# A change to a kernel

A Trainium2 kernel in Tile. Each change is traced through the code before it is run; then its result is given, and at the end why.

## The inputs

From the reference program:

~~~python
D_MODEL = 1024
BATCH = 1
SEQ = 512
DEPTH = 2
CHUNK = 64
Q_BLOCK = 128
N_MIXERS = 2
MEM_LEN = 256
MEM_WIDTH = D_MODEL // 4
MEM_HEADS = 4
MEM_HEAD_DIM = MEM_WIDTH // MEM_HEADS
TOKEN_WIDTH = D_MODEL - MEM_WIDTH
MIX_WIDTH = TOKEN_WIDTH + MEM_WIDTH
DIFF_HEAD_DIM = 64
DIFF_HEADS = TOKEN_WIDTH // (2 * DIFF_HEAD_DIM)
DIFF_PROJ = 3 * TOKEN_WIDTH + MEM_WIDTH
GLA_HEADS = 4
GLA_V_DIM = TOKEN_WIDTH // GLA_HEADS
GLA_K_DIM = GLA_V_DIM // 2
GLA_GATE_RANK = 16
GLA_GATE_TAU = 16.0
GLA_PROJ = 2 * GLA_HEADS * GLA_K_DIM + 2 * TOKEN_WIDTH + GLA_GATE_RANK + MEM_WIDTH
REL_BUCKETS = 32
REL_MAX_DIST = 128
D_FF = ((8 * D_MODEL // 3 + 127) // 128) * 128
CONV_WIDTH = 3
EPS = 1e-6
N_DIFF_LAYERS = (DEPTH + N_MIXERS - 1) // N_MIXERS
N_GLA_LAYERS = DEPTH // N_MIXERS
kernel_name = 'hybrid_diffattn_gla_memxattn_convffn'
_drawn_inputs = setup_inputs
def setup_inputs(seed: int = 0) -> dict:
    key = jax.random.key(seed)
    ks = jax.random.split(key, 21)
    f32 = jnp.float32
    def nrm(k, shape, scale):
        return jax.random.normal(k, shape, f32) * scale
    def gain(k, shape):
        return 1.0 + 0.05 * jax.random.normal(k, shape, f32)
    return {
        'x': nrm(ks[0], (BATCH, SEQ, D_MODEL), 1.0),
        'mem': nrm(ks[1], (BATCH, MEM_LEN, D_MODEL), 1.0),
        'rel_bias': nrm(ks[2], (REL_BUCKETS, DIFF_HEADS), 0.5),
        'attn_norm': gain(ks[3], (DEPTH, D_MODEL)),
        'ffn_norm': gain(ks[4], (DEPTH, D_MODEL)),
        'mem_norm': gain(ks[5], (DEPTH, D_MODEL)),
        'w_in_diff': nrm(ks[6], (N_DIFF_LAYERS, D_MODEL, DIFF_PROJ), D_MODEL ** -0.5),
        'diff_qk_norm': gain(ks[7], (N_DIFF_LAYERS, 2, DIFF_HEAD_DIM)),
        'diff_lambda': nrm(ks[8], (N_DIFF_LAYERS, 4, DIFF_HEAD_DIM), 0.1),
        'diff_out_norm': gain(ks[9], (N_DIFF_LAYERS, 2 * DIFF_HEAD_DIM)),
        'w_in_gla': nrm(ks[10], (N_GLA_LAYERS, D_MODEL, GLA_PROJ), D_MODEL ** -0.5),
        'gla_gate_w': nrm(ks[11], (N_GLA_LAYERS, GLA_GATE_RANK, GLA_HEADS * GLA_K_DIM), GLA_GATE_RANK ** -0.5),
        'gla_gate_b': nrm(ks[12], (N_GLA_LAYERS, GLA_HEADS * GLA_K_DIM), 0.1),
        'gla_out_norm': gain(ks[13], (N_GLA_LAYERS, GLA_V_DIM)),
        'w_mem_kv': nrm(ks[14], (DEPTH, D_MODEL, 2 * MEM_WIDTH), D_MODEL ** -0.5),
        'mem_qk_norm': gain(ks[15], (DEPTH, 2, MEM_HEAD_DIM)),
        'w_out': nrm(ks[16], (DEPTH, MIX_WIDTH, D_MODEL), MIX_WIDTH ** -0.5),
        'w_up': nrm(ks[17], (DEPTH, D_MODEL, 2 * D_FF), D_MODEL ** -0.5),
        'conv_w': nrm(ks[18], (DEPTH, CONV_WIDTH, 2 * D_FF), CONV_WIDTH ** -0.5),
        'conv_b': nrm(ks[19], (DEPTH, 2 * D_FF), 0.02),
        'w_down': nrm(ks[20], (DEPTH, D_FF, D_MODEL), D_FF ** -0.5),
    }
def setup_inputs(seed=0):
    import zlib
    import numpy as np
    out = dict(_drawn_inputs(seed))
    spreads = {}
    factors = {'mem_norm': 8.0,
     'gla_gate_b': 3.493,
     'gla_out_norm': 12.316,
     'mem_qk_norm': 8.0,
     'conv_b': 2.956}
    for name, (base, spread) in spreads.items():
        noise = np.random.default_rng([zlib.crc32(name.encode()), seed]).standard_normal(out[name].shape)
        drawn = base * np.exp(spread * noise) if base else spread * noise
        out[name] = __import__('jax').numpy.asarray(drawn.astype(out[name].dtype))
    for name, factor in factors.items():
        out[name] = (out[name] * factor).astype(out[name].dtype)
    return out
~~~

## The kernel

This version passes the check below. Parts that the changes do not touch are left out, as marked.

~~~python
import math
from bisect import bisect
from collections import deque
from contextlib import ExitStack
from itertools import cycle
import concourse.bass as bass
import concourse.tile as tile
from concourse import mybir
from concourse._compat import with_exitstack
F32 = mybir.dt.float32
F32R = mybir.dt.float32r
I32 = mybir.dt.int32
AF = mybir.ActivationFunctionType
ALU = mybir.AluOpType
AX = mybir.AxisListType
PSUM = bass.MemoryType.PSUM
DRAM = bass.MemoryType.DRAM
D = 1024
S = 512
KT = D // 128
NB = S // 128
MEM = 256
DFF = 2816
NJ = 2 * DFF // 128
EPS = 1e-6
LAM_INIT = 0.8 - 0.6 * math.exp(-0.3 * 0)
WTILE = 1024
HALVES = (6, 5)
XS = 36
WB = 6
STEPS, FILL = (8, 16), (4.65, 1.95, 1.8)
TOGETHER = (((0, 2), (0, 0)), ((0, 3),), ((0, 1), (1, 1)), ((1, 2), (1, 0)), ((1, 3),))
NT = 3 * len(TOGETHER)
PREPARE, FINISH = {4: 2, 5: 3, 9: 4, 10: 5}, {6: 0, 8: 1, 11: 2, 13: 3, 16: 4}
MLOGITS = {4: 0, 5: 1, 6: 2, 7: 3}
K8 = tuple(range(KT))
C4 = tuple(range(4))
PASS = ([[(c, (0, 1, 6, 7, 2)) for c in C4], [(c, (3, 4, 5)) for c in C4]],
        [[(c, (0, 1, 2, 6, 7)) for c in (0, 1, 2)] + [(3, (0, 1, 2))],
         [(c, (3, 4, 5)) for c in (0, 1, 2)] + [(3, (6, 7, 3, 4, 5))]])
def _pieces():
    plan = []
    def piece(key, name, i, ks, *ranges):
        plan.append((key, name, i, ks, ranges))
    for l in range(2):
        if l == 0:
            w = "w_in_diff"
            piece(("qk", 0), w, 0, K8, (0, 256), (768, 1024))
            piece(("vm", 0), w, 0, K8, (1536, 1792), (2304, 2560))
            piece(("qk", 1), w, 0, K8, (256, 512), (1024, 1280))
            piece(("kv", 0), "w_mem_kv", 0, K8, (0, 512))
            piece(("v", 1), w, 0, K8, (1792, 2304))
            piece(("qk", 2), w, 0, K8, (512, 768), (1280, 1536))
            piece(("kv", 1), "w_mem_kv", 1, K8, (0, 512))
        else:
            w = "w_in_gla"
            piece(("gm", 1), w, 0, K8, (2304, 2576))
            for c in range(5):
                piece(("g", c), w, 0, K8, (512 * c, min(512 * c + 512, 2304)))
        for i, part in enumerate(PASS[l]):
            for c, ks in part:
                piece(("o", l, i, c), "w_out", l, ks, (256 * c, 256 * c + 256))
        base = 0
        for nq in HALVES:
            for q in range(base, base + nq):
                piece(("ua", l, q), "w_up", l, K8, (256 * q, 256 * q + 256))
                piece(("ug", l, q), "w_up", l, K8, (DFF + 256 * q, DFF + 256 * q + 256))
            for c in range(4):
                piece(("dn", l, base, c), "w_down", l, tuple(range(2 * base, 2 * base + 2 * nq)),
                      (256 * c, 256 * c + 256))
            base += nq
    return plan
def _blocks():
    out = []
    for key, name, i, ks, ranges in _pieces():
        w = sum(b - a for a, b in ranges)
        step = WTILE // w
        out.append([(name, i, ks[j:j + step], ranges, w) for j in range(0, len(ks), step)])
    return out
class Filler:
    def __init__(self):
        self.q = deque()
        self.credit = 0.0
    def add(self, cost, fn):
        self.q.append((cost, fn))
    def mark(self, name):
        self.q.append((0.0, name))
    def _pop(self):
        cost, fn = self.q.popleft()
        if isinstance(fn, str):
            return fn
        fn()
        self.credit -= cost
        return None
    def fill(self, us):
        self.credit = min(self.credit, 0.0) + us
        while self.q and (self.credit > 0 or isinstance(self.q[0][1], str)):
            self._pop()
    def need(self, name):
        if any(fn == name for _, fn in self.q):
            credit = self.credit
            while self._pop() != name:
                pass
            self.credit = credit
    def flush(self):
        while self.q:
            self._pop()
        self.credit = 0.0
@with_exitstack
def trunk(ctx, tc, head_d, x_t, mem_t, wpack, cols_a_d, cols_d, conv_d, gate_d, rel_bias, diff_lambda, consts, onehot, out):
    nc = tc.nc
    mm = nc.tensor.matmul
    V, A, G = nc.vector, nc.scalar, nc.gpsimd
    perm = ctx.enter_context(tc.tile_pool(name="perm", bufs=1))
    xs = ctx.enter_context(tc.tile_pool(name="xs", bufs=1))
    wp = ctx.enter_context(tc.tile_pool(name="wp", bufs=2))
    cp = ctx.enter_context(tc.tile_pool(name="cp", bufs=4))
    ps = ctx.enter_context(tc.tile_pool(name="ps", bufs=2, space=PSUM))
    dr = ctx.enter_context(tc.tile_pool(name="dr", bufs=1, space=DRAM))
    ctx.enter_context(tc.manual_schedule(engines={mybir.EngineType.PE}))
    def bank(tag):
        return ps.tile([128, 512], F32, name=f"ps_{tag}", tag=tag)
    def xtile():
        return xs.tile([128, S], F32, name="xt", tag="xs", bufs=XS)
    def split_tiles(pool=None, tag="xs", bufs=XS):
        pool = pool or xs
        return (pool.tile([128, S], F32R, name=tag + "h", tag=tag, bufs=bufs),
                pool.tile([128, S], F32R, name=tag + "l", tag=tag, bufs=bufs))
    def small(name, bufs=None):
        return cp.tile([128, 16], F32, name=name, tag=name, bufs=bufs)
    def blk(b, w=128):
        return slice(w * b, w * b + w)
    C = perm.tile([128, 512], F32, name="C")
    ident = C[:, 0:128]
    MP, MF = C[:, 128:256].bitcast(I32), C[:, 256:384].bitcast(I32)
    ones = C[:, 384:512]
    eps = perm.tile([128, 1], F32, name="eps")
    V.memset(eps, EPS)
    def transpose(dst, src):
        n = src.shape[0]
        nc.tensor.transpose(dst, src, ident[:n, :n])
    def tables(name):
        tc.keep_in_program_order(A.preload_act_table_set(name))
    def newton(v, y, t):
        V.tensor_mul(t, y, y)
        V.scalar_tensor_tensor(t, t, -0.5, v, op0=ALU.mult, op1=ALU.mult)
        V.scalar_tensor_tensor(y, t, 1.5, y, op0=ALU.add, op1=ALU.mult)
    def rsqrt(src, n, inv, on_dve=False, y=None):
        v, t = small("rs_v")[:, :n], small("rs_t")[:, :n]
        y = small("rs_y")[:, :n] if y is None else y
        V.tensor_scalar(v, src, inv, EPS, op0=ALU.mult, op1=ALU.add)
        if on_dve:
            V.tensor_scalar(t.bitcast(I32), v.bitcast(I32), 1, None, op0=ALU.logical_shift_right)
            V.tensor_scalar(y.bitcast(I32), t.bitcast(I32), -1.0, 1597463007.0, op0=ALU.mult, op1=ALU.add)
            newton(v, y, t)
            newton(v, y, t)
        else:
            A.activation(y, src, AF.Ln, scale=inv, bias=eps)
            A.activation(y, y, AF.Exp, scale=-0.5)
        newton(v, y, t)
        return y
    plan, blocks, made = _pieces(), _blocks(), []
    at = [0]
    def split_weights(c, raw, hi, lo, pin=()):
        ins = A.copy(hi[:, c], raw[:, c]), V.tensor_sub(lo[:, c], raw[:, c], hi[:, c].bitcast(F32))
        for i in pin:
            tc.keep_in_program_order(ins[i])
    def raw_tile():
        return wp.tile([128, WTILE], F32, name="raw", tag="raw", bufs=3)
    def load_raw(raw, n):
        nc.sync.dma_start(raw[:, :n], wpack[at[0], :, :n])
        at[0] += 1
        return raw
    order = [(i, len(b[2]), b[4]) for i, piece in enumerate(blocks) for b in piece]
    first_of = [sum(len(q) for q in blocks[:i]) for i in range(len(blocks) + 1)]
    done, raw_q = [0], deque()
    def ahead():
        while len(raw_q) < 3 and done[0] + len(raw_q) < len(order):
            _, n, w = order[done[0] + len(raw_q)]
            raw_q.append(load_raw(raw_tile(), n * w))
    def make_block(raws=None, pin=()):
        i, n, w = order[done[0]]
        if raws is None:
            ahead()
            raw = raw_q.popleft()
        else:
            raw = raws.pop(0)
        done[0] += 1
        while len(made) <= i:
            made.append([])
        hi, lo = (wp.tile([128, WTILE], F32R, name=t, tag=t, bufs=WB) for t in ("whi", "wlo"))
        split_weights(slice(0, n * w), raw, hi, lo, (0,) if i == 2 else pin)
        made[i] += [(hi[:, blk(j, w)], lo[:, blk(j, w)]) for j in range(n)]
        if raws is None:
            ahead()
    used = [0]
    def weights(key, by_block=False):
        i = used[0]
        assert plan[i][0] == key, (plan[i][0], key)
        limit = first_of[i] + WB if by_block else first_of[min(i + 2, len(plan))]
        while done[0] < min(max(limit, first_of[i + 1]), len(order)):
            make_block()
        used[0] += 1
        parts, made[i] = made[i], None
        return parts
    def freed(i, k):
        if k in [sum(len(b[2]) for b in blocks[i][:j + 1]) - 1 for j in range(len(blocks[i]))] and done[0] < len(order):
            make_block(pin=(0, 1))
    def split(hi, lo, src, gain):
        A.activation(hi, src, AF.Copy, scale=gain)
        V.scalar_tensor_tensor(lo, src, gain, hi.bitcast(F32), op0=ALU.mult, op1=ALU.subtract)
    F = Filler()
    def gemm(sh, sl, nb, key, w, evac, hook=None):
        got, open_ = [], {}
        piece = [q[0] for q in plan].index(key)
        def unit(b, k0, k1):
            if not got:
                got.extend(weights(key, True))
            if k0 == 0:
                open_[b] = bank("mm")[:, :w]
            p = open_[b]
            for k in range(k0, k1):
                hi, lo = got[k]
                mm(p, sh[k][:, blk(b)], hi, start=k == 0, stop=False)
                mm(p, sh[k][:, blk(b)], lo, start=False, stop=False)
                mm(p, sl[k][:, blk(b)], hi, start=False, stop=k == KT - 1)
                if b == nb - 1:
                    freed(piece, k)
            if k1 == KT:
                if hook is not None and b == 0:
                    hook()
                evac(b, open_.pop(b))
        for b in range(nb):
            for k in range(0, KT, 2):
                F.add(6 * w / 2370.0, lambda b=b, k=k: unit(b, k, k + 2))
    def product(p, parts, n, pairs, ids=None):
        ids = range(len(parts)) if ids is None else ids
        first, last = (ids[0], ids[-1]) if len(ids) == len(parts) else (0, len(parts) - 1)
        for i in ids:
            (hi, lo), (bh, bl) = parts[i], pairs[i]
            mm(p, hi[:, blk(n)], bh, start=i == first, stop=False)
            mm(p, hi[:, blk(n)], bl, start=False, stop=False)
            mm(p, lo[:, blk(n)], bh, start=False, stop=i == last)
    xT = [None] * KT
    xh, xl = [None] * KT, [None] * KT
    xres = dr.tile([KT, 128, S], F32, name="xres")
    bias_d = dr.tile([6, 640], F32, name="bias_d")
    cols_a = perm.tile([128, 32], F32, name="cols_a")
    cols = perm.tile([128, 26], F32, name="cols")
    cv = [perm.tile([128, 4, NJ], F32, name=f"cv{l}") for l in range(2)]
    nlam = perm.tile([128, 1], F32, name="nlam")
    kmT = [None, perm.tile([128, 2, MEM], F32, name="kmT1")]
    vm = [None, perm.tile([128, 2, MEM], F32, name="vm1")]
    r_x = perm.tile([128, 3, 4], F32, name="r_x")
    r_mem = perm.tile([128, 2], F32, name="r_mem")
    def col(i, t=cols):
        return t[:, i:i + 1]
# ... lines 258 to 265 left out
    def group_norm(pool, y, nb, ng, d, on_dve=False):
        ss = small("ss")
        for b in range(0, nb, 2):
            sq = xtile()[:, :2 * ng * d]
            A.activation(sq, y[:, b:b + 2].rearrange("p b n -> p (b n)"), AF.Square)
            V.reduce_sum(ss[:, b * ng:(b + 2) * ng], sq.rearrange("p (g d) -> p g d", d=d), axis=AX.X)
        r = rsqrt(ss[:, :nb * ng], nb * ng, 1.0 / d, on_dve)
        yv = y.rearrange("p b (g d) -> p (b g) d", d=d)
        V.tensor_mul(yv, yv, r.unsqueeze(2).to_broadcast([128, nb * ng, d]))
    def bias_rows(rb, oh, bs):
        for c in (slice(0, 512), slice(512, 640)):
            n = c.stop - c.start
            p = bank("lg")
            mm(p[:6, :n], rb, oh[:, c], start=True, stop=True)
            V.tensor_copy(bs[c.start // 512], p[:6, :n])
    def lam(lv, lp):
        l2 = small("l2", 1)[:, :2]
        lv4 = lv.rearrange("p (a c b) -> p a c b", a=2, c=2)
        V.tensor_mul(lp, lv4[:, :, 0], lv4[:, :, 1])
        V.reduce_sum(l2, lp, axis=AX.X)
        A.activation(l2, l2, AF.Exp)
        V.scalar_tensor_tensor(nlam, l2[:, 1:2], -LAM_INIT, l2[:, 0:1], op0=ALU.add, op1=ALU.subtract)
# ... lines 288 to 290 left out
    def squares(src, acc):
        sq = xtile()
        A.activation(sq, src, AF.Square)
        if acc[0] is not None:
            V.tensor_add(sq, sq, acc[0])
        acc[0] = sq
    def token_rsqrt(tag, sq, nb, y, on_dve=False):
        p = bank(tag)
        for b in range(nb):
            mm(p[:, b:b + 1], sq[:, blk(b)], ones[:, 0:1], start=True, stop=True)
        return rsqrt(p[:, :nb], nb, 1.0 / D, on_dve, y=y)
    def small_vectors():
        for c in (c_dq, c_mq(0), c_mq(1)):
            V.tensor_scalar_mul(c, c, 0.125)
        V.tensor_scalar_mul(c_do, c_do, 1.0 - LAM_INIT)
        for t in range(3):
            V.tensor_scalar_mul(c_go(t), c_go(t), 0.5)
        lam(lv, xtile()[:, 0:128].rearrange("p (a b) -> p a b", a=2))
    E = mybir.EngineType
    load = nc.sync.dma_start
    with tc.tile_pool(name="ini", bufs=1) as ip, tc.manual_schedule(engines={E.Activation, E.DVE, E.Pool, E.SP}):
        idle = ip.tile([128, 512], F32, name="idle")
        rb = ip.tile([32, 6], F32, name="rb")
        oh = ip.tile([32, 640], F32, name="oh")
        bs = xtile()[:6], xtile()[:6, :128]
        lv = xtile()[:, :256]
        G.memset(idle, 0.0)
        p = bank("tp")
        for n in (512, 320):
            mm(p[:, :n], idle[:, 0:128], idle[:, :n], start=True, stop=True)
        raws = [ip.tile([128, WTILE], F32, name=f"raw{i}") for i in range(4)]
        for t in (blk(0, S // 2), blk(1, S // 2)):
            A.dma_start(raws[0][:, t], wpack[0, :, t])
        head = ip.tile([128, 32 + S], F32, name="head")
# ... lines 325 to 342 left out
        def operands(k):
            if k % 2 == 0:
                split_w[0] = [wp.tile([128, WTILE], F32R, name=n, tag=n, bufs=WB) for n in ("whi", "wlo")]
# ... lines 346 to 348 left out
            if k == 0:
# ... lines 350 to 352 left out
                for t in (blk(0, S // 2), blk(1, S // 2)):
                    split(xh[0][:, t], xl[0][:, t], xT[0][:, t], col(0, head))
            else:
                split(xh[k], xl[k], xT[k], col(k, head))
                split_weights(c, raws[k // 2], hi, lo)
# ... lines 358 to 393 left out
    def mem_squares():
        for i in range(4):
            squares(memT[i], mem_acc)
        sq = mem_acc[0]
        V.tensor_add(sq[:, 0:256], sq[:, 0:256], sq[:, 256:512])
    def mem_kv(l):
        hs, ls = [None] * KT, [None] * KT
        km = [None]
        def operands(ks=range(KT)):
            if l == 0:
                mem_squares()
            if km[0] is None:
                km[0] = xtile().rearrange("p (b n) -> p b n", b=2)
            for k in ks:
                if k % 2 == 0:
                    mh, ml = split_tiles()
                c = blk(k % 2, 256)
                hs[k], ls[k] = mh[:, c], ml[:, c]
                split(hs[k], ls[k], memT[k // 2][:, c], c_mem(l, k))
        def ev(b, p):
            A.activation(km[0][:, b], p[:, :256], AF.Copy, scale=r_mem[:, b:b + 1])
            A.activation(vm[l][:, b], p[:, 256:], AF.Copy, scale=r_mem[:, b:b + 1])
        def keys(tag="lg"):
            F.need(f"kv{l}")
            p = bank(tag)
            for hp in range(2):
                for b in range(2):
                    transpose(p[:, 256 * hp + 128 * b:256 * hp + 128 * b + 128], km[0][:, b, blk(hp)])
            A.activation(kmT[l].rearrange("p a b -> p (a b)"), p, AF.Copy, scale=c_mk(l))
        gemm(hs, ls, 2, ("kv", l), 512, ev,
             (lambda: token_rsqrt("lg", mem_acc[0], 2, r_mem)) if l == 0 else None)
        F.add(0.0, lambda: group_norm(None, km[0], 2, 4, 64))
        F.mark(f"kv{l}")
        return operands, keys
    class MemAttn:
        def __init__(self, pool, l, qm, mix, on_dve):
            self.pool, self.l, self.qm, self.mix, self.on_dve = pool, l, qm, mix, on_dve
            self.live = {}
        def norm(self):
            group_norm(self.pool, self.qm, NB, 4, 64, self.on_dve)
        def queries(self):
            self.qT = [xtile() for _ in range(2)]
            for hp in range(2):
                p = bank("tp")
                for b in range(NB):
                    transpose(p[:, blk(b)], self.qm[:, b, blk(hp)])
                A.activation(self.qT[hp], p, AF.Copy, scale=c_mq(self.l))
        def logits(self, *blocks):
            banks = [(bank(tag), bank(tag)) for _, tag in zip(blocks, ("lg", "sm"))]
            for b, pl in zip(blocks, banks):
                for hp in range(2):
                    for j in range(2):
                        hh = blk(j, 64)
                        mm(pl[j][:, blk(hp, 256)], self.qT[hp][hh, blk(b)], kmT[self.l][hh, hp], start=True, stop=True)
            for b, pl in zip(blocks, banks):
                self.softmax(b, pl)
# ... lines 450 to 463 left out
        def turn(self, u):
            pe = self.live[u]
            pt = bank("tp")
            for t in range(4):
                transpose(pt[:, blk(t)], pe[:, blk(t)])
            pT = xtile()
            (V.tensor_copy if self.l or u % 2 == 0 else A.copy)(pT, pt)
            self.live[u] = pT
        def values(self, pair):
            if pair == 0:
                for hp in range(2):
                    self.mix[6 + hp] = split_tiles() if self.l else split_tiles(self.pool, "mx", 4)
            po = bank("sm")
            for b in range(2):
                pT = [self.live.pop(2 * (2 * pair + b) + j) for j in range(2)]
                for hp in range(2):
                    for kb in range(2):
                        for j in range(2):
                            mm(po[blk(j, 64), blk(2 * hp + b)], vm[self.l][:, kb, blk(2 * hp + j, 64)],
                               pT[j][:, blk(2 * hp + kb)], start=kb == 0, stop=kb == 1)
            for hp in range(2):
                mh, ml = self.mix[6 + hp]
                split(mh[:, blk(pair, 256)], ml[:, blk(pair, 256)], po[:, blk(hp, 256)], 1.0)
    def diff_layer(pool, mix, acc):
        r = r_x[:, 0]
        qm = pool.tile([128, NB, MEM], F32, name="qm", bufs=1)
        kmT[0] = pool.tile([128, 2, MEM], F32, name="kmT0", bufs=1)
        vm[0] = pool.tile([128, 2, MEM], F32, name="vm0", bufs=1)
        v0 = pool.tile([128, NB, 256], F32, name="v0", bufs=1)
        v12 = pool.tile([128, NB, 512], F32, name="v12", bufs=1)
        vs = [v0, v12[:, :, 0:256], v12[:, :, 256:512]]
        qk = {}
        def halves(d0, d1):
            def ev(b, p):
                A.activation(d0[:, b], p[:, :256], AF.Copy, scale=r[:, b:b + 1])
                A.activation(d1[:, b], p[:, 256:], AF.Copy, scale=r[:, b:b + 1])
            return ev
        def project_qk(pr):
            qk[pr] = (pool.tile([128, NB, 256], F32, name="qs", bufs=1),
                      pool.tile([128, NB, 256], F32, name="ks", bufs=1))
            gemm(xh, xl, NB, ("qk", pr), 512, halves(*qk[pr]))
            F.mark(f"qk{pr}")
        heads, pairs = {}, {}
        def norms(pr, i):
            F.need(f"qk{pr}")
            group_norm(pool, qk[pr][i], NB, 4, 64)
        def prepare(h):
            pr, j = divmod(h, 2)
            t2 = []
            for src, g, nm in zip(qk[pr], (c_dq, c_dk), ("qT", "kT")):
                dst = pool.tile([128, S], F32, name=nm, bufs=3)
                p = bank("tp")
                for b in range(NB):
                    transpose(p[:, blk(b)], src[:, b, blk(j)])
                A.activation(dst, p, AF.Copy, scale=g)
                t2.append(dst)
            if j == 0:
                pairs[pr] = dict(s2=small("smd").rearrange("p (m b) -> p m b", b=8), nm=small("nmd"), rc=small("rcd"))
            heads[h] = dict(q=t2[0], k=t2[1], v=vs[pr], j=j, left=NB)
        live = {}
        def members(t):
            pr, s = divmod(t, len(TOGETHER))
            out, at = [], 0
            for j, i in TOGETHER[s]:
                out.append((2 * pr + j, i, 4 * j + i, at))
                at += 128 * (i + 1)
            return pr, out, at
        def bias(h):
            bt = heads[h]["bt"] = pool.tile([128, S], F32, name="bt", bufs=2)
            src = bass.AP(tensor=bias_d.tensor, offset=bias_d[h].offset + 1, ap=[[1, 128], [1, 512]])
            nc.sync.dma_start(bt, src)
            G.memset(bt[0:64, 0:64], -1e30)
        def logits(t):
            pr, group, _ = members(t)
            P = pairs[pr]
            s2, nm, rc = P["s2"], P["nm"], P["rc"]
            for h, _, _, _ in group:
                if "bt" not in heads[h]:
                    bias(h)
            pls = bank("lg"), bank("lg")
            for h, i, _, at in group:
                nk = 128 * (i + 1)
                cuts = (0, nk) if i == 0 else (0, nk // 2, nk)
                for k0, k1 in zip(cuts, cuts[1:]):
                    for m in range(2):
                        hh = blk(m, 64)
                        mm(pls[m][:, at + k0:at + k1], heads[h]["q"][hh, blk(i)], heads[h]["k"][hh, k0:k1],
                           start=True, stop=True)
            e = xtile(), xtile()
            for m in range(2):
                for h, i, g, at in group:
                    c = slice(at, at + 128 * (i + 1))
                    n1 = nm[:, 8 * m + g:8 * m + g + 1]
                    V.tensor_tensor_reduce(
                        out=e[m][:, c], in0=pls[m][:, c], in1=heads[h]["bt"][:, 127 + 128 * i::-1], scale=-1.0,
                        scalar=1e38, op0=ALU.add, op1=ALU.min, accum_out=n1)
                    A.activation(e[m][:, c], e[m][:, c], AF.Exp, scale=-1.0, bias=n1,
                                 accum_out=s2[:, m, g:g + 1])
            ids = sorted(g for _, _, g, _ in group)
            step = max(ids[-1] - ids[0], 1)
            b, lr = slice(ids[0], ids[-1] + 1, step), slice(8 + ids[0], 9 + ids[-1], step)
            V.reciprocal(rc[:, b], s2[:, 1, b])
            V.scalar_tensor_tensor(rc[:, lr], rc[:, b], nlam, s2[:, 0, b], op0=ALU.mult, op1=ALU.mult)
            for _, i, g, at in group:
                c = slice(at, at + 128 * (i + 1))
                V.scalar_tensor_tensor(e[1][:, c], e[1][:, c], rc[:, 8 + g:9 + g], e[0][:, c],
                                       op0=ALU.mult, op1=ALU.add)
            live[t] = e[1]
        def turn(t):
            _, _, n = members(t)
            pt = bank("tp")
            for c in range(0, n, 128):
                transpose(pt[:, c:c + 128], live[t][:, c:c + 128])
            wT = xtile()
            A.copy(wT[:, :n], pt[:, :n])
            live[t] = wT
        def values(t):
            pr, group, _ = members(t)
            wT = live.pop(t)
            for h, i, _, at in group:
                H = heads[h]
                if "po" not in H:
                    F.need(f"v{pr}")
                    H["po"] = bank("sm")
                for kb in range(i + 1):
                    mm(H["po"][:, blk(i)], wT[:, at + 128 * kb:at + 128 * kb + 128], H["v"][:, kb, blk(H["j"])],
                       start=kb == 0, stop=kb == i)
                H["left"] -= 1
                if H["left"] == 0:
                    output(h, pairs[pr]["s2"][:, 0, 4 * H["j"]:4 * H["j"] + NB])
        def output(h, s0):
            po = heads[h]["po"]
            rs, ss, sq = small("rs0")[:, :NB], small("ss")[:, :NB], xtile()
            V.reciprocal(rs, s0)
            for b in range(NB):
                A.activation(sq[:, blk(b)], po[:, blk(b)], AF.Square, scale=rs[:, b:b + 1], accum_out=ss[:, b:b + 1])
            V.tensor_mul(rs, rs, rsqrt(ss, NB, 1.0 / 128))
            o = heads[h]["o"] = pool.tile([128, NB, 128], F32, name="o", bufs=2)
            V.tensor_mul(o, po.rearrange("p (b d) -> p b d", d=128), rs.unsqueeze(2).to_broadcast([128, NB, 128]))
        def finish(h):
            p = bank("tp")
            for b in range(NB):
                transpose(p[:, blk(b)], heads[h]["o"][:, b])
            mh, ml = split_tiles()
            split(mh, ml, p, c_do)
            mix[h] = (mh, ml)
        qk[0] = (pool.tile([128, NB, 256], F32, name="qs", bufs=1),
                 pool.tile([128, NB, 256], F32, name="ks", bufs=1))
        ev = halves(*qk[0])
        for b in range(NB):
            ev(b, first[b])
        norms(0, 0)
        norms(0, 1)
        gemm(xh, xl, NB, ("vm", 0), 512, halves(v0, qm))
        F.mark("v0")
        F.fill(18.0)
        prepare(0)
        F.fill(1.2)
        prepare(1)
        ma = MemAttn(pool, 0, qm, mix, False)
        for t in range(NT + 3):
            if t == 0:
                project_qk(1)
                ops0, keys0 = mem_kv(0)
                gemm(xh, xl, NB, ("v", 1), 512, lambda b, p: A.activation(
                    v12[:, b], p, AF.Copy, scale=r[:, b:b + 1]))
                F.mark("v1")
                project_qk(2)
            if t == 2:
                ops0()
                ma.norm()
            if t == 6:
                ops1, keys1 = mem_kv(1)
            if t in (7, 8):
                ops1((2, 3) if t == 7 else (6, 7))
            if t == 14:
                keys1()
            if t == 10:
                load_x(x_t)
                out_proj(0, mix, 0, None)
            if t == 16:
                rest = out_proj(0, mix, 1, acc, 5)
            f = FILL[bisect(STEPS, t)]
            new = t - 1 in PREPARE
            if t < NT and not new:
                logits(t)
            if 0 <= t - 2 < NT:
                values(t - 2)
            if t < NT and new:
                logits(t)
            if t in FINISH:
                finish(FINISH[t])
            F.fill(f)
            if 0 <= t - 1 < NT:
                turn(t - 1)
            if t == 4:
                keys0("tp")
            if t - 1 in MLOGITS:
                ma.turn(2 * MLOGITS[t - 1])
            if t in (7, 10):
                ma.values(t // 10)
            if t in MLOGITS:
                ma.logits(MLOGITS[t])
            if t == NT + 2:
                F.flush()
            if t == 8:
                F.need("qk2")
                norms(2, 1)
            F.fill(f / 2)
            if t in PREPARE:
                prepare(PREPARE[t])
            if t == 3:
                norms(1, 0)
                norms(1, 1)
            if t == 7:
                norms(2, 0)
            if t in (6, 7):
                ops1((0, 1) if t == 6 else (4, 5))
            F.fill(f / 2)
            if t - 1 in MLOGITS:
                ma.turn(2 * MLOGITS[t - 1] + 1)
            if t == 3:
                ma.queries()
            if t == NT + 2:
                finish(5)
        rest()
        F.flush()
    def gla_layer(pool, mix, acc):
        r = r_x[:, 2]
        qm = pool.tile([128, NB, MEM], F32, name="qm", bufs=1)
        q = pool.tile([128, NB, 384], F32, name="q", bufs=1)
        k = pool.tile([128, NB, 384], F32, name="k", bufs=1)
        v = pool.tile([128, NB, 768], F32, name="gv", bufs=1)
        rr = pool.tile([128, NB, 768], F32, name="rr", bufs=1)
        gl = pool.tile([128, NB, 16], F32, name="gl", bufs=1)
        gl3, gw3 = split_tiles()
        gl3, gw3 = gl3[:96], gw3[:96, :384]
        rq, rh = small("rq", 2), small("rh", 1)
        def scales():
            token_rsqrt("sm", acc[0], NB, r_x[:, 2], True)
            V.tensor_scalar_mul(rq[:, :NB], r, 96.0 ** -0.5)
            V.tensor_scalar_mul(rh[:, :NB], r, 0.5)
        def copy(dst, src, b, sc=r):
            A.activation(dst, src, AF.Copy, scale=sc[:, b:b + 1])
        def ev_gl(b, p):
            copy(gl[:, b], p[:, :16], b)
            copy(qm[:, b], p[:, 16:], b)
        def ev_r(b, p, off, w):
            th = xtile()[:, :w]
            d = rr[:, b, off:off + w]
            A.activation(th, p, AF.Tanh, scale=rh[:, b:b + 1])
            copy(d, p, b)
            V.scalar_tensor_tensor(d, th, 1.0, d, op0=ALU.add, op1=ALU.mult)
        def ev0(b, p):
            copy(q[:, b], p[:, :384], b, rq)
            copy(k[:, b, :128], p[:, 384:], b)
        def ev1(b, p):
            copy(k[:, b, 128:], p[:, :256], b)
            copy(v[:, b, :256], p[:, 256:], b)
        gemm(xh, xl, NB, ("gm", 1), 272, ev_gl, scales)
        F.flush()
        gemm(xh, xl, NB, ("g", 0), 512, ev0)
        gemm(xh, xl, NB, ("g", 1), 512, ev1)
        F.mark("qk")
        gemm(xh, xl, NB, ("g", 2), 512, lambda b, p: copy(v[:, b, 256:], p, b))
        F.mark("v")
        gemm(xh, xl, NB, ("g", 3), 512, lambda b, p: ev_r(b, p, 0, 512))
        F.mark("r0")
        gemm(xh, xl, NB, ("g", 4), 256, lambda b, p: ev_r(b, p, 512, 256))
        F.mark("r1")
        ma = MemAttn(pool, 1, qm, mix, True)
        G.memset(gl3.bitcast(F32), 1.0)
        G.memset(gl3[32:64].bitcast(F32), 0.0)
        gw = xtile()[:96, :384]
        G.memset(gw, 0.0)
        for b in range(3):
            load(gw[32 * b:32 * b + 17], gate_d)
        A.copy(gw3, gw)
        V.tensor_sub(gw3[64:96], gw[64:96], gw3[64:96].bitcast(F32))
        F.fill(1.0)
        p = bank("tp")
        for b in range(NB):
            transpose(p[:16, blk(b)], gl[:, b])
        A.copy(gl3[0:16], p[:16])
        A.copy(gl3[64:80], p[:16])
        V.tensor_sub(gl3[32:48], p[:16], gl3[0:16].bitcast(F32))
        ma.norm()
        F.fill(2.0)
        keep = xtile()[:96]
        G.memset(keep, 1.0)
        G.memset(keep.rearrange("p (c n) -> p c n", n=64)[:, :, 0:1], 0.0)
        sums = []
        for h in range(4):
            pz = bank(("lg", "sm")[h % 2])
            mm(pz[:96], gw3[:, blk(h, 96)], gl3, start=True, stop=True)
            t, la = xtile()[:96], xtile()[:96]
            A.activation(t, pz[:96], AF.Abs)
            A.activation(t, t, AF.Exp, scale=-1.0)
            A.activation(t, t, AF.Ln, bias=1.0)
            V.scalar_tensor_tensor(la, pz[:96], 0.0, t, op0=ALU.min, op1=ALU.subtract)
            sums.append(pool.tile([96, S], F32, name=f"gs{h}", bufs=1))
            V.tensor_tensor_scan(sums[h], keep, la, 0.0, op0=ALU.mult, op1=ALU.add)
            F.fill(1.5)
            if h == 1:
                ma.queries()
        tables("exp_and_others")
        F.fill(2.5)
        for t, f in enumerate((5.0, 4.0, 3.5, 5.0, 4.0, 2.5)):
            if t % 3:
                for j in range(2):
                    ma.turn(4 * (t // 3) + 2 * (t % 3 - 1) + j)
            else:
                if t == 3:
                    ma.values(0)
                ma.logits(*((0, 1), (2, 3))[t // 3])
            F.fill(f)
        ma.values(1)
        egs = [xtile()[:96] for _ in range(2)]
        ie, ed, qi, ke, ki = (xtile()[:96] for _ in range(5))
        s = xtile()
        G.memset(s, 0.0)
        sv = s.rearrange("p (b n) -> p b n", b=NB)
        kd, o_, qx, e2 = {}, {}, {}, {}
        def decays(h):
            g, eg = sums[h], egs[h % 2]
            ends = small("hb")[:96, :8].rearrange("p (b c) -> p b c", b=NB)
            e2[h] = small("e2")[:96, :NB]
            g4 = g.rearrange("p (b c n) -> p b c n", b=NB, c=2)
            V.tensor_copy(ends[:, :, 1:2], g4[:, :, 1, 63:64])
            V.tensor_add(ends[:, :, 0:1], g4[:, :, 0, 63:64], g4[:, :, 1, 63:64])
            V.tensor_sub(ed.rearrange("p (c n) -> p c n", n=64),
                         ends.rearrange("p b c -> p (b c)").unsqueeze(2).to_broadcast([96, 8, 64]),
                         g.rearrange("p (c n) -> p c n", n=64))
            A.activation(eg, g, AF.Exp, scale=1.0 / 16)
            A.activation(ie, g, AF.Exp, scale=-1.0 / 16)
            A.activation(ed, ed, AF.Exp, scale=1.0 / 16)
            A.activation(e2[h], ends[:, :, 0], AF.Exp, scale=1.0 / 16)
        def products(h):
            eg = egs[h % 2].rearrange("p (b c n) -> p b c n", b=NB, c=2)
            hs = blk(h, 96)
            pq, pk = bank("tp"), bank("tp")
            for b in range(NB):
                transpose(pq[:96, blk(b)], q[:, b, hs])
            for b in range(NB):
                transpose(pk[:96, blk(b)], k[:, b, hs])
            x = qx[h] = pool.tile([96, NB, 192], F32, name="qx", bufs=2)
            x = x.rearrange("p b (c n) -> p b c n", n=64)
            V.tensor_mul(qi, pq[:96], ie)
            V.tensor_mul(x[:, :, 0:3:2], pq[:96].rearrange("p (b c n) -> p b c n", b=NB, c=2), eg)
            V.tensor_mul(ke, pk[:96], egs[h % 2])
            V.tensor_mul(ki, pk[:96], ie)
            V.tensor_mul(x[:, :, 1], x[:, :, 2], eg[:, :, 0, 63:64].to_broadcast([96, NB, 64]))
            V.tensor_mul(ed, pk[:96], ed)
        def scores(h):
            pp = bank("lg")
            for b in range(NB):
                mm(pp[:, blk(b)], ke[:, blk(b)], qi[:, blk(b)], start=True, stop=True)
            V.copy_predicated(sv, MF.unsqueeze(1).to_broadcast([128, NB, 128]),
                              pp.rearrange("p (b n) -> p b n", b=NB))
        def past_scores(h, b2):
            pp = bank("lg")
            for b in (2 * b2, 2 * b2 + 1):
                mm(pp[:, blk(b % 2, 192)], ki[:, blk(b)], qx[h][:, b], start=True, stop=True)
            pv = pp[:, :384].rearrange("p (b c n) -> p b c n", b=2, c=3)
            V.copy_predicated(
                sv[:, 2 * b2:2 * b2 + 2].rearrange("p b (c n) -> p b c n", c=2),
                MP.rearrange("p (c n) -> p c n", c=2).unsqueeze(1).to_broadcast([128, 2, 2, 64]), pv[:, :, 0:3:2])
            A.copy(sv[0:64, 2 * b2:2 * b2 + 2, 64:128], pv[0:64, :, 1])
        def turn_keys(h):
            pt = bank("tp")
            for b in range(3):
                transpose(pt[:, blk(b, 96)], ed[:, blk(b)])
            kd[h] = pool.tile([128, 3, 96], F32, name="kd", bufs=1)
            A.copy(kd[h].rearrange("p b d -> p (b d)"), pt[:, :288])
        state = {}
        def states(h, b2):
            if h:
                F.need("v")
            p = bank("lg")
            bs = (0, 1) if b2 == 0 else (2,)
            for b in bs:
                mm(p[:96, blk(b % 2, 192)], kd[h][:, b], v[:, b, blk(h, 192)], start=True, stop=True)
            for b in bs:
                sl = p[:96, blk(b % 2, 192)]
                sn = pool.tile([96, 192], F32, name="st", bufs=4)
                if b == 0:
                    V.tensor_copy(sn, sl)
                else:
                    V.scalar_tensor_tensor(sn, state[b - 1], e2[h][:, b:b + 1], sl, op0=ALU.mult, op1=ALU.add)
                state[b] = sn
        def outputs(h, b2):
            hv = blk(h, 192)
            if b2 == 0:
                o_[h] = pool.tile([128, NB, 192], F32, name="go", bufs=2)
            po = bank("sm")
            for b in (2 * b2, 2 * b2 + 1):
                oc = blk(b % 2, 192)
                mm(po[:, oc], s[:, blk(b)], v[:, b, hv], start=True, stop=b == 0)
                if b:
                    mm(po[:, oc], qx[h][:, b, 0:128], state[b - 1], start=False, stop=True)
            A.copy(o_[h][:, 2 * b2:2 * b2 + 2].rearrange("p b d -> p (b d)"), po[:, :384])
        def gate(pair):
            F.need(f"r{pair}")
            for h in (2 * pair, 2 * pair + 1):
                V.tensor_mul(rr[:, :, blk(h, 192)], rr[:, :, blk(h, 192)], o_[h])
        def finish(pair):
            for t in range(3 * pair, 3 * pair + 3):
                p = bank("tp")
                for b in range(NB):
                    transpose(p[:, blk(b)], rr[:, b, blk(t)])
                mh, ml = split_tiles()
                split(mh, ml, p, c_go(t % 3))
                mix[t] = (mh, ml)
                F.fill(1.2)
        decays(0)
        F.need("qk")
        F.fill(2.5)
        products(0)
        F.fill(2.5)
        f = 3.6
        for h in range(4):
            scores(h)
            past_scores(h, 0)
            F.fill(f)
            past_scores(h, 1)
            turn_keys(h)
            if h < 3:
                decays(h + 1)
            F.fill(f)
            states(h, 0)
            states(h, 1)
            if h < 3:
                products(h + 1)
            F.fill(f)
            if h == 2:
                gate(0)
            outputs(h, 0)
            outputs(h, 1)
            group_norm(pool, o_[h], NB, 1, 192, True)
            F.fill(f)
            if h == 2:
                finish(0)
                load_x(xres)
                out_proj(1, mix, 0, None)
        gate(1)
        F.fill(5.6)
        finish(1)
        F.flush()
    def load_x(src):
        for k in range(KT):
            xT[k] = xtile()
            nc.sync.dma_start(xT[k], src[k])
    def update(n, p, gain, acc):
        V.tensor_add(xT[n], xT[n], p)
        if gain is None:
            return
        xh[n], xl[n] = split_tiles()
        split(xh[n], xl[n], xT[n], gain(n))
        squares(xT[n], acc)
    def out_proj(l, mix, part, acc, late=None):
        got, kk = {}, dict(PASS[l][part])
        turns = cycle(("mm", "mm", "sm", "sm") if late is not None else ("mm", "sm") if acc else ("mm",))
        def unit(n, i):
            c, ks = n // 2, kk[n // 2]
            if i == 0:
                if c not in got:
                    got[c] = weights(("o", l, part, c))
                got["p", n] = bank(next(turns))
            p = got["p", n]
            product(p, got[c], n % 2, [mix[k] for k in ks], (i,))
            if i == len(ks) - 1:
                update(n, p, None if acc is None else (lambda k: c_ffn(l, k)), acc)
        def give(units):
            for u in units:
                F.add(0.65, lambda u=u: unit(*u))
# ... lines 939 to 946 left out
    def ffn(pool, l, acc):
        rB = pool.tile([128, S], F32, name="rB", bufs=1)
        us = [pool.tile([128, S + 128], F32, name=f"u{i}", bufs=1)[:, :S + 2] for i in range(4)]
# ... lines 950 to 952 left out
        def up(parts, n):
            i = nu[0]
            nu[0] += 1
            p = bank("mm" if i % 4 < 2 else "sm")
            product(p, parts, n, list(zip(xh, xl)))
            return p, us[i % 4]
        def conv(p, u, j):
            V.tensor_mul(u[:, 2:], p, rB)
            c = pool.tile([128, S], F32, name="cvo", bufs=6)
            A.activation(c, u[:, 2:], AF.Identity, scale=cv[l][:, 2, j:j + 1], bias=cv[l][:, 3, j:j + 1])
            V.scalar_tensor_tensor(c, u[:, 1:S + 1], cv[l][:, 1, j:j + 1], c, op0=ALU.mult, op1=ALU.add)
            V.scalar_tensor_tensor(c, u[:, 0:S], cv[l][:, 0, j:j + 1], c, op0=ALU.mult, op1=ALU.add)
            return c
        def row_scales(sq):
            p = bank("tp")
            mm(p, ones, sq, start=True, stop=True)
            v, t = xtile(), xtile()
            A.activation(rB, p, AF.Ln, scale=1.0 / D, bias=eps)
            V.tensor_scalar(v, p, 1.0 / D, EPS, op0=ALU.mult, op1=ALU.add)
            A.activation(rB, rB, AF.Exp, scale=-0.5)
            newton(v, rB, t)
        base = 0
        for half, nq in enumerate(HALVES):
            mids = []
            for q in range(base, base + nq):
                wa = weights(("ua", l, q))
                wg = None
                for n in range(2):
# ... lines 981 to 988 left out
                    V.tensor_mul(ca, ca, cg)
                    mh, ml = split_tiles() if len(mids) < 5 else split_tiles(pool, "mid", 18)
                    A.copy(mh, ca)
                    V.tensor_sub(ml, ca, mh.bitcast(F32))
# ... lines 993 to 997 left out
            for c in range(4):
                pn = bank("lg"), bank("tp")
                parts = weights(("dn", l, base, c))
                for n in range(2):
                    product(pn[n], parts, n, mids)
                for n in range(2):
                    if last and l == 1 and c == 3 and n == 1:
# ... lines 1005 to 1007 left out
                        continue
                    update(2 * c + n, pn[n], (lambda k: c_attn(1, k)) if last and l == 0 else None, acc2)
                    if last and l == 0:
                        nc.sync.dma_start(xres[2 * c + n], xT[2 * c + n])
# ... lines 1012 to 1016 left out
    for l in range(2):
        with tc.tile_pool(name=f"at{l}", bufs=2) as pool:
            mix = [None] * 8
            sums, acc = acc, [None]
            if l == 0:
                diff_layer(pool, mix, acc)
            else:
                gla_layer(pool, mix, sums)
                out_proj(1, mix, len(PASS[1]) - 1, acc)
                F.flush()
        with tc.tile_pool(name=f"ff{l}", bufs=2) as pool:
# ... lines 1028 to 1044 left out
def kernel(**inputs):
# ... lines 1046 to 1053 left out
    def wide(a, n):
        return a.reshape(n, 128).T
    blocks = [b for piece in _blocks() for b in piece]
    wpack = np.zeros((len(blocks), 128, WTILE), np.float32)
    for i, (name, l, ks, ranges, w) in enumerate(blocks):
# ... lines 1059 to 1081 left out
    for name, a in layouts.items():
        a = np.ascontiguousarray(a)
        arrays[f"in_{name}_dram"] = a
        args.append(nc.dram_tensor(f"in_{name}_dram", a.shape, mybir.dt.from_np(a.dtype),
                                   kind="ExternalInput").ap())
    args.append(nc.dram_tensor("out_0_dram", (KT, 128, S), F32, kind="ExternalOutput").ap())
# ... lines 1088 to 1092 left out
~~~

## The check

Each version is built for the chip and then run in the instruction-level simulator with its race detector on. The run must end, and the outputs must be finite and agree with the reference within bounds. A version can fail by a data race, a semaphore race, a deadlock, NaN or inf, wrong values, a read of memory that it has not written, or a refusal by the build. The simulator fills memory that was never written with NaN and refuses most reads of bytes that still belong to an earlier tile. Tile gives a tile its slot at its first write; tiles of one tag take their slots in the order in which the code first writes them, while other ready work may be reordered; a deadlock over slots is found when the kernel is built.

## Change 1, to the kernel above

~~~diff
--- before.py
+++ after.py
@@ -32,7 +32,7 @@
 TOGETHER = (((0, 2), (0, 0)), ((0, 3),), ((0, 1), (1, 1)), ((1, 2), (1, 0)), ((1, 3),))
 NT = 3 * len(TOGETHER)
 PREPARE, FINISH = {4: 2, 5: 3, 9: 4, 10: 5}, {6: 0, 8: 1, 11: 2, 13: 3, 16: 4}
-MLOGITS = {4: 0, 5: 1, 6: 2, 7: 3}
+MLOGITS, MVALUES = {2: 0, 3: 1, 4: 2, 5: 3}, {5: 0, 7: 1}
 K8 = tuple(range(KT))
 C4 = tuple(range(4))
 PASS = ([[(c, (0, 1, 6, 7, 2)) for c in C4], [(c, (3, 4, 5)) for c in C4]],
@@ -47,8 +47,8 @@
             w = "w_in_diff"
             piece(("qk", 0), w, 0, K8, (0, 256), (768, 1024))
             piece(("vm", 0), w, 0, K8, (1536, 1792), (2304, 2560))
+            piece(("kv", 0), "w_mem_kv", 0, K8, (0, 512))
             piece(("qk", 1), w, 0, K8, (256, 512), (1024, 1280))
-            piece(("kv", 0), "w_mem_kv", 0, K8, (0, 512))
             piece(("v", 1), w, 0, K8, (1792, 2304))
             piece(("qk", 2), w, 0, K8, (512, 768), (1280, 1536))
             piece(("kv", 1), "w_mem_kv", 1, K8, (0, 512))
@@ -616,26 +616,25 @@
         norms(0, 1)
         gemm(xh, xl, NB, ("vm", 0), 512, halves(v0, qm))
         F.mark("v0")
-        F.fill(18.0)
+        ops0, keys0 = mem_kv(0)
+        F.fill(12.0)
         prepare(0)
-        F.fill(1.2)
+        F.fill(2.5)
         prepare(1)
+        ops0()
+        F.fill(5.0)
         ma = MemAttn(pool, 0, qm, mix, False)
         for t in range(NT + 3):
             if t == 0:
                 project_qk(1)
-                ops0, keys0 = mem_kv(0)
                 gemm(xh, xl, NB, ("v", 1), 512, lambda b, p: A.activation(
                     v12[:, b], p, AF.Copy, scale=r[:, b:b + 1]))
                 F.mark("v1")
                 project_qk(2)
-            if t == 2:
-                ops0()
-                ma.norm()
-            if t == 6:
+            if t == 4:
                 ops1, keys1 = mem_kv(1)
-            if t in (7, 8):
-                ops1((2, 3) if t == 7 else (6, 7))
+            if 4 <= t < 8:
+                ops1((2 * t - 8, 2 * t - 7))
             if t == 14:
                 keys1()
             if t == 10:
@@ -656,34 +655,29 @@
             F.fill(f)
             if 0 <= t - 1 < NT:
                 turn(t - 1)
-            if t == 4:
-                keys0("tp")
             if t - 1 in MLOGITS:
                 ma.turn(2 * MLOGITS[t - 1])
-            if t in (7, 10):
-                ma.values(t // 10)
+            if t in MVALUES:
+                ma.values(MVALUES[t])
             if t in MLOGITS:
                 ma.logits(MLOGITS[t])
             if t == NT + 2:
                 F.flush()
-            if t == 8:
-                F.need("qk2")
-                norms(2, 1)
+            if t == 0:
+                F.need("v0")
+                ma.norm()
             F.fill(f / 2)
             if t in PREPARE:
                 prepare(PREPARE[t])
-            if t == 3:
-                norms(1, 0)
-                norms(1, 1)
-            if t == 7:
-                norms(2, 0)
-            if t in (6, 7):
-                ops1((0, 1) if t == 6 else (4, 5))
+            if t in (3, 7):
+                norms((t + 1) // 4, 0)
+                norms((t + 1) // 4, 1)
             F.fill(f / 2)
             if t - 1 in MLOGITS:
                 ma.turn(2 * MLOGITS[t - 1] + 1)
-            if t == 3:
+            if t == 1:
                 ma.queries()
+                keys0("tp")
             if t == NT + 2:
                 finish(5)
         rest()
~~~

### Trace

1. The hunks in order:
- `MLOGITS` moves from t = 4..7 to 2..5. The new `MVALUES` maps t = 5 and 7 to pairs 0 and 1.
- `_pieces` places ("kv", 0) before ("qk", 1): same ranges, width 512, 4 blocks.
- `mem_kv(0)` is queued before the loop, fills become 12.0, 2.5, 5.0, and `ops0()` runs before the loop (tag "xs").
- `mem_kv(1)` moves to t = 4, with `ops1` in pairs at t = 4..7.
- `keys0("tp")` and `ma.queries()` move to t = 1, `ma.norm()` to t = 0, `ma.values` to 5 and 7 ("sm" bank), and both `norms(2, ·)` to t = 7.

2. Does the key order still satisfy `assert plan[i][0] == key`? The plan is qk0, vm0, kv0, qk1, v1, qk2, kv1. The gemms are queued as vm0, kv0, qk1, v1, qk2, then kv1 at t = 4. The first `out_proj` comes at t = 10. The orders agree. `wpack` is built from the same `_blocks()`, so host data follows. Piece 2, special in `make_block`, has four blocks of 1024 columns under either name. How the left-out start consumes piece 0 is not visible, but pieces 0 and 1 are unchanged.

3. Can a kv0 unit run while `hs[k]` is still None? A 512-wide unit costs 6·512/2370 = 1.296, and vm0 has 16. Taking the queue as empty at zero credit, `fill(12.0)` runs 10 units (credit -0.96) and `fill(2.5)` runs 2 (-1.05). After `ops0()`, `fill(5.0)` runs 4 (-1.24). That makes 16, and the "v0" mark pops. kv0 starts at t = 0, after `ops0()`.

4. Are r_mem, km and vm[0] written before they are read? Unit b = 0 calls `hook()` before `evac`, so `token_rsqrt` writes r_mem first, from `mem_acc[0]` set by `ops0`. kv0 costs 10.37. With 9.3 credit per iteration it ends in the first fill of t = 1. `keys0` then calls `F.need("kv0")`, which also pops the zero-cost `group_norm`. kmT[0] is written at the end of t = 1, and `ma.logits(0)` reads it at t = 2.

5. Is qm complete at `ma.norm()`? `F.need("v0")` stands before it, and vm0 already ended before the loop. `queries` at t = 1 reads the normalised qm and c_mq. c_mq is scaled in `small_vectors` together with c_dq, which `prepare(0)` already uses; the call itself is left out.

6. Does `values` find its turned tiles? Logits of block 0 at t = 2 give u = 0, 1, turned at t = 3; u = 2, 3 turn at t = 4; u = 4, 5 at t = 5; u = 6, 7 at t = 6. `ma.values(0)` at t = 5 pops 0..3 and `ma.values(1)` at t = 7 pops 4..7. All have been turned by then.

7. Could kv1 units meet missing `hs`? kv0 + qk1 + v1 + qk2 cost 10.37 + 3·20.74 = 72.6. `ops1` runs (0,1), (2,3), (4,5), (6,7) at the tops of t = 4, 5, 6, 7. Credit through t = 6 is 65.1 - 1.24 = 63.9, so kv1 cannot begin before t = 7, when all eight exist. `need("qk2")` in `norms(2, 0)` stops at that mark.

8. Could qk2's evacuation into "qs" (bufs=1) wait on transposes issued behind it? qk[1] is last read by `prepare(3)` at t = 5. Credit there is 46.5 + 6.98 - 1.24 = 52.2. v1 ends at 51.84, so only one qk2 unit has run; the b = 0 evacuation needs four. `prepare(3)` precedes it. qk[1]'s evacuation likewise follows `prepare(0)` and `prepare(1)`. `norms(1, ·)` at t = 3 comes after qk1 (31.1 against 33.6). No cycle forms.

9. PSUM "sm", two slots: is a bank free for `ma.values`? Head 0's po is emptied by `output(0)` in `values(2)` at t = 4. Head 1's is held from t = 4 to t = 6. At t = 5 head 1 plus `ma.values(0)` make 2. At t = 7 head 2 plus `ma.values(1)` make 2. "lg" and "tp" banks are used up inside each call, the hook's included. These fit.

10. Tag "xs", 36 slots: does the earlier memory work overrun it? Tiles that a later instruction still needs are counted, with one softmax tile per u assumed (softmax is partly left out).
- Before the loop: xh/xl 16, memT 4, kv0 operands 8, square sum 1 = 29. Two e tiles at t = 0 make 31.
- t = 1: before kv0 ends, 29 + e1(0) + two new e = 32. Then the operands and sum go, and km0 and qT fit easily.
- t = 4: 16 + memT 4 + qT 2 + u0..3 4 + wT(2), e1(3) = 28; `ops1` adds 2, giving 30; later peaks near 32.
- t = 5: 16 + memT 3 + operands 2 + qT 2 + six u + wT(3), e1(4) = 31; `ops1` makes 33, then memT[1] goes. `values(3)` frees one before `logits(5)` adds two: 33. `ma.values(0)` then frees four before `ma.logits(3)`.
- t = 6: 16 + memT 1 + operands 6 + four u + diff tiles and mix[0]'s two stay near 32.

11. The tightest trip is t = 7. After `ops1((6, 7))`: xh/xl 16, operands 8, mix[0] 2, u4..7 4, wT(5) and e1(6) 2 = 32. `logits(7)` comes before `values(5)` here and adds two: 34. Charging km1 at creation gives 35, though its slot is taken only at its first write, in kv1's evacuation. That is under 36. `ma.values(1)` then frees four, and the end of qk2 frees sixteen before `load_x` at t = 10. The margin is small but positive.

12. The pool "mx" tiles (4) are first written at t = 5 and first read by `out_proj` at t = 10. Both halves, `blk(0,256)` and `blk(1,256)`, are written by t = 7. Splitting norms(2) over fewer steps changes no data: `qk[2]` is read by `prepare(4)` at t = 9.

13. Operands keep their engines and dtypes, since only call positions move. Operands keep their engines and dtypes aside, Tile orders the accesses, those of two engines to one PSUM bank tile included, which meets the Trainium skill's warning about PSUM bank collisions between engines.

14. Weighing: no fault was found. The riskiest new access is the overlap of kv1's operands with xh/xl in "xs" at t = 7. It is closed by the 34 to 35 count and by `ma.values(1)` freeing u4..7 there. The left-out softmax temporaries are the remaining uncertainty. The forecast is a pass.

Verdict before the run: it passes the check (chance of passing: 84 in 100).

### Result

The version passed the check.

## Why change 1 passed

A near version read memory that it had not written, or went out of bounds:

~~~text
RuntimeError: Attempt to read data for sbuf tensor qm_397 (id: 86) accessed memory that's potentially conflicting with
  - oh_104 (line 314, id: 23)
~~~

From that version to this one:

~~~diff
--- before.py
+++ after.py
@@ -618,12 +618,11 @@
         F.mark("v0")
         ops0, keys0 = mem_kv(0)
-        F.fill(10.0)
+        F.fill(12.0)
         prepare(0)
-        F.fill(1.2)
+        F.fill(2.5)
         prepare(1)
         ops0()
-        F.fill(8.0)
+        F.fill(5.0)
         ma = MemAttn(pool, 0, qm, mix, False)
-        ma.norm()
         for t in range(NT + 3):
             if t == 0:
@@ -665,4 +664,7 @@
             if t == NT + 2:
                 F.flush()
+            if t == 0:
+                F.need("v0")
+                ma.norm()
             F.fill(f / 2)
             if t in PREPARE:
@@ -674,7 +676,6 @@
             if t - 1 in MLOGITS:
                 ma.turn(2 * MLOGITS[t - 1] + 1)
-            if t == 0:
+            if t == 1:
                 ma.queries()
-            if t == 1:
                 keys0("tp")
             if t == NT + 2:
~~~

The easiest break is `ma.norm()` reading `qm` before ("vm", 0) has evacuated it. That gemm is 16 filler units of 6·512/2370 = 1.296, and token block 3 of `qm` is written only by the 16th.

In the near version `F.fill(10.0)` runs 8 units (credit -0.37), `F.fill(1.2)` runs 1 (-0.46) and `F.fill(8.0)` runs 6. That makes 15, and `ma.norm()` follows at once. `group_norm` squares `y[:, b:b + 2]`, so its second pass takes in block 3. No earlier code had written it, and Tile had no write to order the read after. The message names `qm` over bytes of `oh`, a tile of the closed "ini" pool. The `Square` read is the likely one.

In this version 12.0, 2.5 and 5.0 run 10 + 2 + 4 = 16 units before the loop. `F.need("v0")` then stands before `ma.norm()`. By this count it finds its mark already popped, but it would drain the units if the fills fell short. The code of `Filler` issues a queued writer only when it is popped, and a read issued ahead of it gets no dependency on it. The message confirms the effect.

The trace in hindsight. The forecast was right. Steps 3 and 5 decide it: 10 + 2 + 4 units complete vm0, and "`F.need("v0")` stands before it". The same arithmetic gives 15 units for the near version, which fits its message.

Two details of the trace are false, and neither changes the verdict. Step 4 lets `F.need("kv0")` pop the `group_norm`. The first fill of t = 1 runs the last kv0 unit with 2.34 of credit left, so that fill pops both the `group_norm` and the mark, and the `need` finds nothing. Step 10 holds the square sum until kv0 ends and adds km0 afterwards. Seven of the eight kv0 units run at t = 0, so the hook has read the sum and the first evacuation has written km0 by then; one replaces the other, six of the eight operand tiles have had their last read as well, and the count of 32 stands only as an upper bound. The recount confirms 72.6 against 63.9 in step 7, 52.2 against 51.84 in step 8, and 34, or 35 with km1, in step 11.

Step 10 assumed one softmax tile per u and step 5 took `small_vectors` as already called; both touch left-out lines. The pass settles that "xs" has room and that the scaled gains are ready in the simulator. A chip was not run.

To carry over. When a consumer is moved relative to work held in a credit-driven filler queue, count the units issued before it, and look for a `need` on the producer's mark directly ahead of the read. One missing unit leaves its last block unwritten.
